# A change to a kernel

A Trainium2 kernel in raw Bass. Each change is traced through the code before it is run; then its result is given, and at the end why.

## The inputs

From the reference program:

~~~python
D_MODEL = 2048
BATCH = 1
SEQ = 256
DEPTH = 1
ATTN_HEAD_DIM = 64
D_ATTN = D_MODEL // 2
N_ATTN_HEADS = D_ATTN // ATTN_HEAD_DIM
ROT_DIM = ATTN_HEAD_DIM // 4
ROPE_THETA = 500000.0
DILATED_PATTERNS = ((128, 1), (512, 4), (2048, 16))
ATTN_BLOCK = 128
SSM_HEAD_DIM = 64
D_SSM = D_MODEL // 2
N_SSM_HEADS = D_SSM // SSM_HEAD_DIM
SSM_GROUPS = 4
SSM_STATE = 128
CONV_WIDTH = 4
SSD_CHUNK = 128
D_CONV = D_SSM + 2 * SSM_GROUPS * SSM_STATE
DT_MIN = 1e-3
DT_MAX = 1e-1
D_MIX = D_ATTN + D_SSM
D_IN = 3 * D_ATTN + D_SSM + D_CONV + N_SSM_HEADS
N_MEM = 256
N_CROSS_HEADS = 4
CROSS_HEAD_DIM = 128
D_CROSS = N_CROSS_HEADS * CROSS_HEAD_DIM
D_FF = 4 * D_MODEL
EPS = 1e-6
PLE_DIM = 256
RMS_EPS = 1e-6
N_HEADS = 16
QK_NOPE_DIM = 128
QK_ROPE_DIM = 64
V_HEAD_DIM = 128
QK_HEAD_DIM = QK_NOPE_DIM + QK_ROPE_DIM
Q_LORA_RANK = 768
KV_LORA_RANK = 512
ROPE_THETA_2 = 10000.0
Q_BLOCK = 128
D_RNN = D_MODEL
RNN_BLOCKS = 16
RNN_BLOCK_DIM = D_RNN // RNN_BLOCKS
LRU_C = 8.0
def setup_inputs(seed=0):
    out = dict(first_inputs(seed))
    for name, value in second_inputs(seed + 1).items():
        if name != "x":
            out[name + "_2"] = value
    return out
def setup_inputs(seed=0):
    import zlib
    import numpy as np
    out = dict(_drawn_inputs(seed))
    spreads = {}
    factors = {'g_q': 4.307,
     'g_k': 3.848,
     'g_attn_out': 3.756,
     'conv_b': 3.072,
     'g_ssm_out': 4.007,
     'g_cross': 8.0,
     'g_mem': 8.0,
     'g_cq': 8.0,
     'g_ck': 8.0,
     'g_mlp': 2.855,
     'b_gate_2': 62.296,
     'q_norm_2': 8.0,
     'kv_norm_2': 5.996,
     'conv_b_2': 41.584,
     'b_rg_a_2': 200.0,
     'b_rg_x_2': 64.0,
     'ple_norm_2': 200.0,
     'w_rg_a_2': 64.0,
     'w_rg_x_2': 7.306,
     'lru_lambda_2': 60.336,
     'ffn_norm_2': 8.0,
     'w_peer_q_2': 4.476,
     'peer_subkeys_2': 4.473,
     'peer_u_2': 4.93,
     'peer_v_2': 4.438,
     'p_2': 6.385,
     'w_ple_gate_2': 8.0,
     'w_ple_proj_2': 6.396}
    for name, (base, spread) in spreads.items():
        noise = np.random.default_rng([zlib.crc32(name.encode()), seed]).standard_normal(out[name].shape)
        drawn = base * np.exp(spread * noise) if base else spread * noise
        out[name] = jnp.asarray(drawn.astype(out[name].dtype))
    for name, factor in factors.items():
        out[name] = (out[name] * factor).astype(out[name].dtype)
    return out
~~~

## The kernel

This version passes the check below. Parts that the changes do not touch are left out, as marked.

~~~python
from contextlib import ExitStack
import numpy as np
import concourse.bass as bass
from concourse import mybir
F32 = mybir.dt.float32
U32 = mybir.dt.uint32
I32 = mybir.dt.int32
R32 = mybir.dt.float32r
ALU = mybir.AluOpType
ACT = mybir.ActivationFunctionType
AXX = mybir.AxisListType.X
NEG = -1e30
EPS = 1e-6
T = 256
# ... lines 15 to 35 left out
class Queue:
    def __init__(self, sem, chain):
        self.sem, self.chain, self.n, self.ops, self.seen = sem, chain, 0, [], {}
    def wait(self, toks):
        for t in toks:
# ... lines 41 to 46 left out
            if self.seen.get(key, 0) < v:
                self.seen[key] = v
                self.ops.append((0, sem, v))
# ... lines 50 to 57 left out
    def tok(self):
        return (self.sem, self.n, id(self))
# ... lines 60 to 70 left out
class Slot:
    def __init__(self, ap, sem):
        self.ap, self.sem, self.n, self.free = ap, sem, 0, None
        SLOTS.append(self)
    def fill(self, q, fn, *toks):
        q.wait([self.free, *toks])
        self.n += 16
        q.ops.append((2, fn, self.sem))
# ... lines 79 to 81 left out
        self.ap, self.free = ap, None
class Ring:
    def __init__(self, items):
        self.items, self.at = items, 0
    def next(self):
        self.at += 1
        return self.items[(self.at - 1) % len(self.items)]
def step(g):
    if g is not None:
        try:
            next(g)
        except StopIteration:
            pass
def drain(g):
    for _ in g:
        pass
def pipeline(gens):
    live = []
    gens = list(gens)
    while gens or live:
        if gens:
            live.append(gens.pop(0))
        for g in list(live):
            try:
                next(g)
            except StopIteration:
                live.remove(g)
        yield
def twice(g):
    for _ in g:
        step(g)
        yield
def build(nc, A, out):
    ctx = ExitStack()
    with ctx:
# ... lines 117 to 122 left out
        X = sb("X", [128, 16, T])
# ... lines 124 to 126 left out
        with nc.sbuf_tensor("BIG", [128, 20480], F32) as BIG:
# ... lines 128 to 134 left out
        TMP = sb("TMP", [128, 2, 1024])
        RS = sb("RS", [128, 2, T])
        SM = sb("SM", [128, 512])
        GT = sb("GT", [128, T])
        KEEP = sb("KEEP", [128, 4, T])
        RX, CX = KEEP[:, 2, :], KEEP[:, 3, :]
        PS = [ctx.enter_context(nc.psum_tensor(f"ps{i}", [128, 512], F32)) for i in range(8)]
        def con(name):
            o, n = co[name]
            return CON[:, o:o + n]
        def vec(name, i=0, n=1):
            o = vo[name][0] + i
            return VEC[:, o:o + n]
        PE = Queue(sem("s_pe"), False)
        V = Queue(sem("s_v"), True)
        S = Queue(sem("s_a"), True)
# ... lines 151 to 155 left out
        norm_bank = Bank(PS[3][:, :])
        score_banks = Ring([Bank(PS[4][:, :]), Bank(PS[5][:, :])])
        tr_bank = Bank(PS[6][:, :])
        out_bank = Bank(PS[7][:, :])
        tmp_free = [None, None]
        tmp_at = [0]
        rs_free = [None, None]
        rs_at = [0]
        def big(o, n):
            return BIG[:, o:o + n]
        def chunks(o, n):
            return BIG[:, o:o + n * T].rearrange("p (c t) -> p c t", t=T)
        def mm(o, l, r, start, stop, *toks, inc=False):
            return PE(lambda e: e.matmul(o, l, r, start=start, stop=stop, skip_group_check=True), *toks, inc=inc)
# ... lines 170 to 172 left out
        def act(o, i, f, *toks, bias=0.0, scale=1.0, acc=None):
            if acc is not None:
                return S(lambda e: e.activation(o, i, f, bias=bias, scale=scale, accum_out=acc), *toks)
            return S(lambda e: e.activation(o, i, f, bias=bias, scale=scale), *toks)
# ... lines 177 to 182 left out
        def tt(o, a, b, op, *toks):
            return V(lambda e: e.tensor_tensor(o, a, b, op), *toks)
# ... lines 185 to 190 left out
        def load(dst, src, name, q=None):
            s = Slot(dst, sem(name))
# ... lines 193 to 195 left out
        XQ = [Slot(X[:, 4 * i:4 * i + 4, :], sem(f"s_x{i}")) for i in range(4)]
# ... lines 197 to 203 left out
        def split(src, hi, lo, toks, war=None):
# ... lines 205 to 248 left out
        def dense(n, K, cw, a, evac, bg=None, parts=1):
            c = 0
            for _ in range(n):
                if parts > 1:
                    assert cw == 128
                b = None
                for u in range(parts):
                    p, t = take(K * cw)
                    for j in range(cw // 128):
                        if u == 0:
                            b = dense_banks.next()
                        x, k0 = (a[u], 0) if isinstance(a, list) else (a, u * K)
                        for k in range(K):
                            last = products(b.ap[:, 0:T], p, k * cw + j * 128, x, k0 + k, u == 0 and k == 0,
                                            u == parts - 1 and k == K - 1, t, b.free, end=(k == K - 1))
                        p.free = last
                        if u == parts - 1:
                            b.free = evac(c, b.ap[:, 0:T], last)
                            c += 1
                    step(bg)
            return last
        def dense_tok(n, K, cw, a, evac, bg=None, parts=1):
            for c in range(n):
                bs = [dense_banks.next() for _ in range(2)]
                for u in range(parts):
                    p, t = take(K * cw)
                    for i, b in enumerate(bs):
                        o = b.ap[:, 0:cw]
                        for k in range(K):
# ... lines 278 to 282 left out
                            last = mm(o, xl, wh, False, end, inc=(k == K - 1))
# ... lines 284 to 288 left out
        class Squares:
            def __init__(self, nch):
                self.nch, self.n, self.todo = nch, 0, []
            def add(self, src, m, *toks):
                i = tmp_at[0] % 2
                tmp_at[0] += 1
                sq = TMP[:, i, 0:m * T].rearrange("p (c t) -> p c t", t=T)
                a = act(sq, src, ACT.Square, *toks, tmp_free[i])
                self.todo.append((i, sq, m, a))
            def flush(self):
                for i, sq, m, a in self.todo:
                    for k in range(m):
                        self.last = mm(norm_bank.ap[:, 0:T], con("ones"), sq[:, k, :], self.n == 0,
                                       self.n == self.nch - 1, a, norm_bank.free, inc=(k == m - 1))
                        self.n += 1
                    tmp_free[i] = self.last
                self.todo = []
        def tmp():
# ... lines 307 to 314 stand in the diff
            sq = Squares(nch)
            for c0 in range(0, nch, 4):
                m = min(4, nch - c0)
                sq.add(src[:, c0:c0 + m, :], m, toks if len(toks) < nch else toks[c0:c0 + m])
                yield
                sq.flush()
            return sq
        def rms_steps(src, nch, dst, gain, n, toks, war=None, sq=None, keep=None, d0=0, scale=None):
            R = scale
            if R is None:
                if sq is None:
                    sq = yield from sums(src, nch, toks)
                sq.flush()
# ... lines 328 to 334 stand in the diff
                if keep is None:
                    i, buf = tmp()
                else:
                    i, buf = None, keep[:, c0:c0 + m, :]
                for c in range(m):
                    t = stt(buf[:, c, :], src[:, c0 + c, :], gain(c0 + c), R, ALU.mult, ALU.mult, toks,
                            war if i is None else tmp_free[i])
                if scale is None:
                    rs_free[r] = t
                t = dst.cut(buf[:, 0:m, :], d0 + c0, m, t, war)
                if i is not None:
                    tmp_free[i] = t
                c0 += m
                yield
        def rms(*args, **kw):
            drain(rms_steps(*args, **kw))
            return V.tok()
        def head_rstd(src, nch, per, n, toks, dst):
# ... lines 353 to 358 stand in the diff
                sq = TMP[:, i, :].rearrange("p (c t) -> p c t", t=T)
# ... lines 360 to 382 stand in the diff
                                        self.a.hi[:, c, :].bitcast(F32), ALU.mult, ALU.subtract, hi, self.war)
# ... lines 384 to 391 stand in the diff
            return tt(o, ps, RX, ALU.mult, *toks)
        def columns(row, c0):
            for i in range(2):
                p = tr(tr_bank.ap[:, i * 128:i * 128 + 128], row[:, i * 128:i * 128 + 128], V.tok(), tr_bank.free,
                       inc=(i == 1))
            tr_bank.free = vcopy(SM[:, c0:c0 + 2], tr_bank.ap[:, 0:256:128], p)
            return tr_bank.free
        def residual(c, ps, tok):
            xt[c] = tt(X[:, c, :], X[:, c, :], ps, ALU.add, tok)
            xn[0].add(c, xt[c])
            return xt[c]
        def residual_only(c, ps, tok):
# ... lines 404 to 410 stand in the diff
                v = stt(P.ap, b.ap, scale, mask, ALU.mult, ALU.add, t, P.free)
                b.free = v
                V(lambda e: e.tensor_reduce(den[:, 0:2], P.ap.rearrange("p (a k) -> p a k", a=2), AXX, ALU.max,
                                            negate=True))
                m = V.tok()
                for i in range(2):
                    a = act(P.ap[:, i * T:i * T + T], P.ap[:, i * T:i * T + T], ACT.Exp, m,
                            bias=den[:, i:i + 1], acc=den[:, 2 + i:3 + i])
            else:
                V(lambda e: e.tensor_reduce(den[:, 0:2], b.ap.rearrange("p (a k) -> p a k", a=2), AXX, ALU.max,
                                            negate=True), t)
                m = ts(den[:, 0:2], den[:, 0:2], scale, None, ALU.mult, None)
                for i in range(2):
                    a = act(P.ap[:, i * T:i * T + T], b.ap[:, i * T:i * T + T], ACT.Exp, m, P.free,
                            bias=den[:, i:i + 1], scale=scale, acc=den[:, 2 + i:3 + i])
                b.free = a
            recip(den[:, 4:6], den[:, 2:4], a)
# ... lines 428 to 435 stand in the diff
                       v, tr_bank.free, inc=(n == len(blocks) - 1))
            P.free = t
            w = 128 * len(blocks)
            a = scopy(PT.ap[:, 0:w], tr_bank.ap[:, 0:w], t, PT.free)
            tr_bank.free = a
            yield
            lo, hi = o.base_partition() if callable(o.base_partition) else o.base_partition, o.shape[0]
            ob = out_bank.ap[lo:lo + hi, 0:T]
            mm(ob, vl(0), PT.ap[:, 0:T], True, False, a, out_bank.free, otok)
            if causal:
                t = mm(out_bank.ap[lo:lo + hi, 128:T], vl(1), PT.ap[:, T:T + 128], False, True, inc=True)
            else:
                t = mm(ob, vl(1), PT.ap[:, T:2 * T], False, True, inc=True)
            PT.free = t
            out_bank.free = scopy(o, ob, t)
            yield
        class Buf:
            def __init__(self, ap):
                self.ap, self.free = ap, None
# ... lines 455 to 464 left out
        VT = big(4096, 2048).rearrange("p (i d) -> p i d", i=2)
        Z = chunks(6144, 8)
        XBC = chunks(8192, 16)
# ... lines 468 to 500 left out
        dense(16, 8, 128, h1, evac_qk, g_an, parts=2)
        drain(g_an)
        qkr = [None] * 16
        def norm_rope():
# ... lines 505 to 507 left out
            for c in range(16):
                b = score_banks.next()
                for j in range(2):
                    t = mm(b.ap[64 * j:64 * j + 64, 0:T], con("ident")[0:32, 2 * c + j:2 * c + j + 1].to_broadcast([32, 64]),
                           rb, True, True, t_r, b.free, inc=(j == 1))
                t = stt(QK[:, c, :], QK[:, c, :], vec("g_q" if c < 8 else "g_k"), b.ap[:, 0:T], ALU.mult, ALU.mult, t)
# ... lines 514 to 516 left out
                yield
                b = score_banks.next()
                p = mm(b.ap[:, 0:T], con("rot1"), QK[:, c, :], True, True, t, b.free, inc=True)
                rt = TMP[:, 1, 0:T]
                t = tt(rt, b.ap[:, 0:T], CS1[:, 1, :], ALU.mult, p, t_cs[0], tmp_free[1])
                b.free = t
                tt(QK[:, c, :], QK[:, c, :], CS1[:, 0, :], ALU.mult, p)
                qkr[c] = tt(QK[:, c, :], QK[:, c, :], rt, ALU.add)
                tmp_free[1] = qkr[c]
# ... lines 526 to 532 stand in the diff
            yield
        def before():
            yield from norm_rope()
            yield from mem_sums()
        g_nr = before()
        t_v = [None]
        def evac_v(i, c0, n, ps, tok):
# ... lines 540 to 546 stand in the diff
            c, lo = h // 2, 64 * (h % 2)
            q, k = QK[lo:lo + 64, c, :], QK[lo:lo + 64, 8 + c, :]
            def score(b, free):
                for i in range(2):
                    t = mm(b[:, i * T:i * T + T], q[:, i * 128:i * 128 + 128], k, True, True,
# ... lines 552 to 559 stand in the diff
        def evac_dt(c, ps, tok):
            t = tt(DT, ps[0:16, :], RX[0:16, :], ALU.mult, tok)
            t_dt[0] = ts(DT, DT, vec("dt_bias")[0:16, :], None, ALU.add, None)
            return t
        dense(1, 8, 128, h1, evac_dt, g_nr, parts=2)
        t_zs = [None] * 8
        t_xbc = [None] * 16
        CK = chunks(2048, 4)
        CV = big(3072, 1024).rearrange("p (i d) -> p i d", i=2)
        def log1p_exp(x, m, y, z, p, tok):
            ts(m, x, 0.0, None, ALU.max, None, tok)
            ts(y, x, -1.0, None, ALU.mult, None)
            t = tt(y, x, y, ALU.min)
            t = act(y, y, ACT.Exp, t)
            ts(z, y, 2.0, None, ALU.add, None, t)
            recip(z, z)
            tt(y, y, z, ALU.mult)
            tt(z, y, y, ALU.mult)
            ts(p, z, 1.0 / 17, None, ALU.mult, None)
            for d in (15, 13, 11, 9, 7, 5, 3):
                stt(p, p, 1.0 / d, z, ALU.add, ALU.mult)
            stt(p, p, 1.0, y, ALU.add, ALU.mult)
            return stt(x, p, 2.0, m, ALU.mult, ALU.add)
        DA = SM[0:16, 0:T]
        ACS = KEEP[0:16, 1, :]
        ACT_ = SM[:, 320:352].rearrange("p (i h) -> p i h", i=2)
        DTT = SM[:, 352:384].rearrange("p (i h) -> p i h", i=2)
        SSB = 14848
        CB = big(SSB, 256).rearrange("p (i l) -> p i l", i=2)
        EE = [big(SSB + 256 + 256 * i, 256) for i in range(2)]
        WW = [Buf(big(SSB + 768 + 256 * i, 256)) for i in range(2)]
        ECS = [Buf(big(SSB + 1280 + 128 * i, 128)) for i in range(2)]
        XW = Buf(SM[:, 384:448])
        PV = Buf(SM[:, 448:512])
        sst = [None] * 8
        def ssd_pre():
            xx = [TMP[0:16, i, j * T:j * T + T] for i in range(2) for j in range(2)]
            V.wait([tmp_free[0], tmp_free[1]])
            t = log1p_exp(DT, *xx, t_dt[0])
            tmp_free[0] = tmp_free[1] = t
            yield
            yield
            al = SM[0:16, 288:289]
            a = act(al, vec("a_log")[0:16, :], ACT.Exp, t)
            ts(DA, DT, al, -1.0, ALU.mult, ALU.mult, a)
            for i in range(2):
                V(lambda e, i=i: e.tensor_tensor_scan(ACS[:, i * 128:i * 128 + 128], con("ones")[0:16, :],
                                                      DA[:, i * 128:i * 128 + 128], 0.0, ALU.mult, ALU.add))
# ... lines 608 to 610 left out
            for src, dst in ((ACS, ACT_), (DT, DTT)):
                for i in range(2):
                    p = tr(tr_bank.ap[:, i * 16:i * 16 + 16], src[:, i * 128:i * 128 + 128], t, tr_bank.free,
                           inc=(i == 1))
# ... lines 615 to 626 left out
        def ssd_x(c0):
            while t_xbc[c0] is None or t_xbc[15] is None:
                yield
            yield
            for i in range(2):
                for c in range(c0, c0 + 4):
                    p = tr(tr_bank.ap[:, (c - c0) * 128:(c - c0) * 128 + 128], XBC[:, c, i * 128:i * 128 + 128],
                           t_xbc[c], tr_bank.free, inc=(c == c0 + 3))
                tr_bank.free = t_xst[0] = vcopy(XST[:, i, c0 * 128:c0 * 128 + 512], tr_bank.ap[:, :], p)
                yield
        t_acs, t_bt, t_xst = [None], [None], [None]
        cbt = [None]
        def ssd_head(h):
            g, c, lo = h // 4, h // 2, 64 * (h % 2)
            Bg, Cg = XBC[:, 8 + g, :], XBC[:, 12 + g, :]
            if h % 4 == 0:
                sb_ = score_banks.next()
                for i in range(2):
                    p = mm(sb_.ap[:, i * 128:i * 128 + 128], Bg[:, i * 128:i * 128 + 128],
                           Cg[:, i * 128:i * 128 + 128], True, True, sb_.free, t_xbc[8 + g], t_xbc[12 + g], inc=(i == 1))
                sb_.free = cbt[0] = tt(CB, sb_.ap[:, 0:T].rearrange("p (i l) -> p i l", i=2),
                                       con("triu").unsqueeze(1).to_broadcast([128, 2, 128]), ALU.mult, p)
            k = h % 2
            sb_ = score_banks.next()
            p = mm(sb_.ap[:, 0:T], con("ident")[0:16, h:h + 1].to_broadcast([16, 128]), ACS, True, True,
                   sb_.free, t_acs[0], inc=True)
            E_ = EE[k]
            for i in range(2):
                t = ts(E_[:, i * 128:i * 128 + 128], sb_.ap[:, i * 128:i * 128 + 128], ACT_[:, i, h:h + 1], 0.0,
                       ALU.subtract, ALU.min, p)
# ... lines 657 to 662 stand in the diff
                t = stt(WW[k].ap[:, i * 128:i * 128 + 128], E_[:, i * 128:i * 128 + 128], DTT[:, i, h:h + 1],
                        CB[:, i, :], ALU.mult, ALU.mult, WW[k].free)
            t = tt(ECS[k].ap, ECS[k].ap, Cg[:, 128:T], ALU.mult, t_xbc[12 + g])
            yield
            p = mm(tr_bank.ap[:, 0:64], BT[:, g * 128:g * 128 + 128], XW.ap, True, True, t_xw, t_bt[0], tr_bank.free, inc=True)
            XW.free = p
            a = scopy(PV.ap, tr_bank.ap[:, 0:64], p, PV.free)
            tr_bank.free = a
            yield
            ob = out_bank.ap[lo:lo + 64, 0:T]
            xs = XST[:, :, h * 64:h * 64 + 64]
            mm(ob[:, 0:128], xs[:, 0, :], WW[k].ap[:, 0:128], True, True, t, t_xst[0], out_bank.free)
            mm(ob[:, 128:T], xs[:, 1, :], WW[k].ap[:, 128:T], True, False)
            p = mm(ob[:, 128:T], PV.ap, ECS[k].ap, False, True, a, inc=True)
            WW[k].free = ECS[k].free = PV.free = p
            y = XBC[lo:lo + 64, c, :]
            t = stt(y, y, vec("d_skip", c)[lo:lo + 64, :], ob, ALU.mult, ALU.add, p)
            out_bank.free = t
            sst[c] = tt(Z[lo:lo + 64, c, :], Z[lo:lo + 64, c, :], y, ALU.mult, t_zs[c])
            yield
        def head_norm(src, toks, g):
            rb = SM[0:4, 0:T]
            t_r = head_rstd(src, 4, 1, 128, toks, rb)
            yield
            for c in range(4):
                b = score_banks.next()
                t = mm(b.ap[:, 0:T], con("ident")[0:4, c:c + 1].to_broadcast([4, 128]), rb, True, True, t_r, b.free,
                       inc=True)
                b.free = stt(src[:, c, :], src[:, c, :], vec(g), b.ap[:, 0:T], ALU.mult, ALU.mult, t)
                yield
        t_attn, t_memcut, ckt = [None], [None], [None] * 4
        mxa = Act(bigr(4096, 8), bigr(0, 8))
        mxs = Act(bigr(16384, 8), bigr(18432, 8))
        def mixers():
            yield from g_nr
            yield from ssd_pre()
            APT[0].free = [tmp_free[0], tmp_free[1]]
            yield from pipeline(attn(h) for h in range(16))
            tmp_free[1] = [tmp_free[1], APT[0].free]
            t_attn[0] = [PE.tok(), S.tok()]
# ... lines 703 to 721 stand in the diff
                                 [sst[2 * g + 1]], t_memcut, d0=2 * g)
        g_bg = mixers()
        def evac_z(c, ps, tok):
            t = scaled(Z[:, c, :], ps, tok)
            if c % 4 == 3:
                z = act(Z[:, c - 3:c + 1, :], Z[:, c - 3:c + 1, :], ACT.Silu, t)
                for j in range(c - 3, c + 1):
                    t_zs[j] = z
            return t
        dense(8, 8, 128, h1, evac_z, g_bg, parts=2)
        ctok = [None] * 16
        def conv(dst, ps, w, b, tok):
            t_ps = scaled(CX, ps, tok)
            t = ts(dst, CX, w(3), b, ALU.mult, ALU.add)
# ... lines 736 to 748 left out
        late = []
        for c in range(17):
            if c < 16:
                late.append(act(mh.hi[:, c, :], MEM[:, c, :], ACT.Identity, t_mem, t_hfree, scale=vec("g_mem", c)))
            if c:
                mh.tok[c - 1] = stt(mh.lo[:, c - 1, :], MEM[:, c - 1, :], vec("g_mem", c - 1),
                                    mh.hi[:, c - 1, :].bitcast(F32), ALU.mult, ALU.subtract, late[c - 1], t_hfree)
        t_memcut[0] = V.tok()
        assert t_attn[0] is not None
        def evac_ck(c, ps, tok):
            ckt[c] = tt(CK[:, c, :], ps, KEEP[:, 0, :], ALU.mult, tok, t_attn[0])
            return ckt[c]
        dense(4, 8, 128, mh, evac_ck, twice(g_bg), parts=2)
        t_cv = [None]
        def evac_cv(i, c0, n, ps, tok):
            t_cv[0] = act(CV[:, i, c0:c0 + n], ps, ACT.Identity, tok, t_rm[0], scale=SM[:, 291 + i:292 + i])
            return t_cv[0]
# ... lines 766 to 772 stand in the diff
        def evac_cq(c, ps, tok):
            cqt[0] = scaled(CQ[:, c, :], ps, tok)
            return cqt[0]
        t_hfree = dense(4, 8, 128, hc, evac_cq, parts=2)
        drain(head_norm(CQ, [cqt[0]], "g_cq"))
        t_cqn = V.tok()
        CP = [Buf(big(4096 + 512 * i, 512)) for i in range(3)]
        CPT = Buf(big(5632, 512))
        cot = [None] * 4
        def cross(h):
            def score(b, free):
                for i in range(2):
                    t = mm(b[:, i * T:i * T + T], CQ[:, h, i * 128:i * 128 + 128], CK[:, h, :], True, True,
                           t_cqn, t_ckn[0], free, inc=(i == 1))
                return t
            den = SM[:, 256 + 8 * (h % 4):264 + 8 * (h % 4)]
# ... lines 789 to 791 left out
        drain(pipeline(cross(h) for h in range(4)))
# ... lines 793 to 814 left out
        CKV, KR, C_Q = chunks(8192, 4), chunks(9216, 1), chunks(9472, 6)
# ... lines 816 to 821 left out
        MASK = Slot(con("mask"), sem("s_mask"))
# ... lines 823 to 829 left out
        c2t = {}
        LOW = BIG[:, 8192:8192 + 11 * T].rearrange("p (c t) -> p c t", t=T)
        def evac_low(c, ps, tok):
            c2t[c] = scaled(LOW[:, c, :], ps, tok, t_bfree)
            return c2t[c]
        dense(11, 8, 128, hn, evac_low, parts=2)
        xrt = [None] * 16
        ytk = [None] * 16
        def evac_xr(c, ps, tok):
            V.wait([t_bfree])
            t_ps, xrt[c] = conv(XR[:, c, :], ps, lambda j: vec("conv_w2", 4 * c + j), vec("conv_b2", c), tok)
            return t_ps
        RA = BIG[:, 17664:18688].rearrange("p (c t) -> p c t", t=T)
        RI = BIG[:, 18688:19712].rearrange("p (c t) -> p c t", t=T)
        RM = TMP[:, 0, :].rearrange("p (c t) -> p c t", t=T)
        def rglru():
            t_prev = None
# ... lines 847 to 852 stand in the diff
                    mm(bk.ap[:, 0:T], WRG[:, c * 128:c * 128 + 128], XR[:, c, :], True, True, t_rg, xrt[c], bk.free)
                    p = mm(bk.ap[:, T:2 * T], WRG[:, 2048 + c * 128:2048 + c * 128 + 128], XR[:, c, :], True, True,
                           inc=True)
                    a = act(RA[:, j, :], bk.ap[:, 0:T], ACT.Sigmoid, p, t_prev, bias=vec("b_a", c))
                    a = act(RI[:, j, :], bk.ap[:, T:2 * T], ACT.Sigmoid, p, bias=vec("b_x", c))
                    bk.free = a
                    t = ts(RA[:, j, :], RA[:, j, :], NSP[:, c:c + 1], None, ALU.mult, None, a)
                    yield
                t = tt(RI, RI, XR[:, c0:c0 + 4, :], ALU.mult)
                a = act(RM, RA, ACT.Tanh, t, tmp_free[0], scale=-1.0)
                a = act(RA, RA, ACT.Exp, t)
                yield
                sq = TMP[:, 1, :].rearrange("p (c t) -> p c t", t=T)
# ... lines 866 to 878 left out
        dense(16, 8, 128, hn, evac_xr, g_rg, parts=2)
# ... lines 880 to 890 left out
        dense(16, 8, 128, hn, evac_yr, g_rg, parts=2)
# ... lines 892 to 899 left out
        dense(16, 8, 128, hn, evac_gate(GR, 16), parts=2)
        t_hfree = dense(16, 8, 128, hn, evac_gate(GA_, 0), parts=2)
        ys = hs_act()
        for c in range(0, 16, 4):
            ys.cut(YR[:, c:c + 4, :], c, 4, ym[c], t_hfree)
        t_yfree = V.tok()
        def rope2(buf, tok):
            bk = score_banks.next()
            p = mm(bk.ap[:, 0:T], con("rot2"), buf, True, True, tok, bk.free, inc=True)
            rt = TMP[:, 1, 0:T]
            t = tt(rt, bk.ap[:, 0:T], CS1[:, 1, :], ALU.mult, p, tmp_free[1], t_trig)
            bk.free = t
            tt(buf, buf, CS1[:, 0, :], ALU.mult, p)
# ... lines 913 to 928 stand in the diff
        V2 = [HF[:, 1, 2048:4096], big(4096, 2048)]
        qt2 = {}
        qpt = [None] * 8
        def evac_uq(c, ps, tok):
            if c < 16:
                qt2[c] = scopy(QN[:, c, :], ps, tok, xo[0])
                return qt2[c]
            qt2[c] = scopy(QP[:, c - 16, :], ps, tok, t_yo)
            return qt2[c]
        t_uq = dense(24, 6, 128, cqs, evac_uq)
# ... lines 939 to 946 left out
        def evac_v2(i, c0, n, ps, tok):
            v2t[0] = scopy(V2[i][:, c0:c0 + n], ps, tok, t_yo, t_uq)
            return v2t[0]
        dense_tok(8, 4, 256, cks, evac_v2)
        MP = [Buf(big(6144, 512)), Buf(big(6656, 512)), Buf(big(7168, 512))]
        t_ckfree = PE.tok()
        MPT = Buf(TMP[:, 0, 0:384])
        mot = [None] * 16
        def mla(h):
            lo = 64 * (h % 2)
            def score(b, free):
                for i in range(2):
# ... lines 959 to 965 stand in the diff
                V.wait([t_mask])
            if h == 0:
                MPT.free = tmp_free[0]
            den = SM[:, 256 + 8 * (h % 4):264 + 8 * (h % 4)]
            yield from softmax_head(MP[h % 3], MPT, den, score, 192.0 ** -0.5, con("mask"), True,
                                    lambda kt: V2[kt][:, h * 128:h * 128 + 128], QN[:, h, :], v2t[0])
            mot[h] = S.tok()
        g_ml = pipeline(mla(h) for h in range(16))
        drain(g_ml)
        tmp_free[0] = MPT.free
# ... lines 976 to 986 left out
        dense(16, 8, 128, os_, evac_ao, parts=2)
        xn[0] = Normed("ffn_norm", PE.tok())
        dense(16, 8, 128, mix, residual, parts=2)
# ... lines 990 to 1006 left out
        gs = Ring([Slot(big(12288 + 2048 * i, 2048), sem(f"s_r{i}")) for i in range(4)])
        def scoring():
# ... lines 1009 to 1022 left out
            for g in range(4):
                while pqt[4 * g + 3] is None:
                    yield
                for i in range(2):
                    bk = score_banks.next()
# ... lines 1028 to 1053 left out
        def route(i, h):
            while sct[i][h // 2] is None:
                yield
            V.wait([sct[i][h // 2], tmp_free[0]])
# ... lines 1058 to 1090 left out
        late = [False]
        def values(i, h, t):
            g, d, den = part(i, h)
            stt(g, g, den[:, 1:2], d, ALU.mult, ALU.mult, t)
            for k in range(16 * h, 16 * h + 16):
                s, t = gather(A["peer_v"], i, k)
                if k == 0:
                    t = ts(ACC[:, i, :], s.ap, GA[:, i, 0:1], None, ALU.mult, None, t, t_hfree)
                else:
                    t = stt(ACC[:, i, :], s.ap, GA[:, i, k:k + 1], ACC[:, i, :], ALU.mult, ALU.add, t)
                s.free = acct[i] = t
                yield
        def part(i, h):
            n = 384 + 2 * (8 * i + h)
            return GA[:, i, 16 * h:16 * h + 16], DOT[:, i, 16 * h:16 * h + 16], SM[:, n:n + 2]
        def experts():
            work = [(i, h) for h in range(8) for i in range(2)]
            routes, ready = chain(work), []
            for i, h in work:
                while ext[i][h] is None:
                    if sct[i][h // 2] is None:
                        yield
                    else:
                        step(routes)
                g, d, den = part(i, h)
# ... lines 1116 to 1127 stand in the diff
            for head in ready:
                yield from values(*head)
        def chain(work):
            for i, h in work:
                yield from route(i, h)
        g_sc, g_ex = scoring(), experts()
        def beside():
            while True:
                step(g_sc)
                step(g_ex)
                yield
        t_hfree = dense(16, 8, 128, hp, evac_pq, beside(), parts=2)
        drain(g_sc)
        t_pqfree = [PE.tok(), S.tok()]
        late[0] = True
# ... lines 1143 to 1152 left out
        for n, _ in enumerate(g_ex):
# ... lines 1154 to 1156 left out
        for c0 in range(0, 16, 2):
            bk = score_banks.next()
# ... lines 1159 to 1174 left out
        sq = Squares(16)
        dense(16, 8, 128, hg, evac_pg, parts=2)
# ... lines 1177 to 1191 left out
        def _(e):
            SP.play(e)
        @block.gpsimd
        def _(e):
            G.play(e)
        @block.scalar
        def _(e):
            S.play(e)
        @block.vector
        def _(e):
            V.play(e)
        @block.tensor
        def _(e):
# ... lines 1205 to 1243 left out
def kernel(**inp):
# ... lines 1245 to 1302 left out
    vec = {
# ... lines 1304 to 1325 left out
~~~

## The check

Each version is built for the chip and then run in the instruction-level simulator with its race detector on. The run must end, and the outputs must be finite and agree with the reference within bounds. A version can fail by a data race, a semaphore race, a deadlock, NaN or inf, wrong values, a read of memory that it has not written, or a refusal by the build. The simulator fills memory that was never written with NaN and refuses most reads of bytes that still belong to an earlier tile.

## Change 1, to the kernel above

~~~diff
--- before.py
+++ after.py
@@ -307,8 +307,8 @@
             i = tmp_at[0] % 2
             tmp_at[0] += 1
             return i, TMP[:, i, :].rearrange("p (c t) -> p c t", t=T)
-        def rstd(sq, dst, n, *war):
-            a = act(dst, norm_bank.ap[:, 0:T], ACT.Sqrt, sq.last, *war, bias=con("eps"), scale=1.0 / n)
+        def rstd(last, dst, n, *war):
+            a = act(dst, norm_bank.ap[:, 0:T], ACT.Sqrt, last, *war, bias=con("eps"), scale=1.0 / n)
             norm_bank.free = a
             recip(dst, dst, a)
         def sums(src, nch, toks):
@@ -328,7 +328,7 @@
                 r = rs_at[0] % 2
                 rs_at[0] += 1
                 R = RS[:, r, :]
-                rstd(sq, R, n, rs_free[r])
+                rstd(sq.last, R, n, rs_free[r])
             c0 = 0
             while c0 < nch:
                 m = min(1 if c0 == 0 else 3 if c0 == 1 else 4, nch - c0)
@@ -353,6 +353,7 @@
             rows = nch * per
             name, w = ("sel2", 30) if per == 2 else ("sel1", 3)
             sel = con(name)
+            bk = score_banks.next()
             for c0 in range(0, nch, 4):
                 i = tmp_at[0] % 2
                 tmp_at[0] += 1
@@ -360,23 +361,34 @@
                 a = act(sq, src[:, c0:c0 + 4, :], ACT.Square, toks, tmp_free[i])
                 for k in range(4):
                     c = c0 + k
-                    p = mm(norm_bank.ap[0:rows, 0:T], sel[:, w - per * c:w - per * c + rows], sq[:, k, :],
-                           c == 0, c == nch - 1, a, norm_bank.free, inc=(k == 3))
+                    p = mm(bk.ap[0:rows, 0:T], sel[:, w - per * c:w - per * c + rows], sq[:, k, :],
+                           c == 0, c == nch - 1, a, bk.free, inc=(k == 3))
                 tmp_free[i] = p
-            a = act(dst, norm_bank.ap[0:rows, 0:T], ACT.Sqrt, p, bias=con("eps")[0:rows, :], scale=1.0 / n)
-            norm_bank.free = a
+            a = act(dst, bk.ap[0:rows, 0:T], ACT.Sqrt, p, bias=con("eps")[0:rows, :], scale=1.0 / n)
+            bk.free = a
             return recip(dst, dst, a)
         class Normed:
             def __init__(self, gain, war, a=None):
                 self.a, self.gain, self.war = a or hs_act(), gain, war
-                self.sq, self.late = Squares(16), []
+                self.late, self.n, self.todo, self.free = [], 0, [], [list(tmp_free)] * 8
             def add(self, c, tok, m=1):
                 for j in range(c, c + m):
                     hi = act(self.a.hi[:, j, :], X[:, j, :], ACT.Identity, tok, self.war, scale=vec(self.gain, j))
                     self.low()
                     self.late.append((j, hi))
-                self.sq.flush()
-                self.sq.add(X[:, c:c + m, :], m, tok)
+                while len(self.todo) > 2 or sum(q[2] for q in self.todo) + m > 8:
+                    self.flush()
+                s = c % 8
+                sq = TMP[:, s // 4, s % 4 * T:(s % 4 + m) * T].rearrange("p (c t) -> p c t", t=T)
+                self.todo.append((s, sq, m, act(sq, X[:, c:c + m, :], ACT.Square, tok, self.free[s:s + m])))
+            def flush(self):
+                s, sq, m, a = self.todo.pop(0)
+                for k in range(m):
+                    self.n += 1
+                    self.last = mm(norm_bank.ap[:, 0:T], con("ones"), sq[:, k, :], self.n == 1, self.n == 16, a,
+                                   norm_bank.free, inc=(k == m - 1))
+                for k in range(s, s + m):
+                    self.free[k] = self.last
             def low(self):
                 for c, hi in self.late:
                     self.a.tok[c] = stt(self.a.lo[:, c, :], X[:, c, :], vec(self.gain, c),
@@ -384,8 +396,10 @@
                 self.late = []
             def done(self):
                 self.low()
-                self.sq.flush()
-                rstd(self.sq, RX, 2048, V.tok())
+                while self.todo:
+                    self.flush()
+                tmp_free[0] = tmp_free[1] = self.last
+                rstd(self.last, RX, 2048, V.tok())
                 return self.a
         xn = [None]
         def scaled(o, ps, *toks):
@@ -404,7 +418,7 @@
             xt[c] = tt(X[:, c, :], X[:, c, :], ps, ALU.add, tok)
             return xt[c]
         xt = [t_x[c // 4] for c in range(16)]
-        def softmax_head(P, PT, den, score, scale, mask, causal, vl, o, otok):
+        def softmax_head(P, PT, den, score, scale, mask, causal, vl, o, otok, ahead=2):
             b = score_banks.next()
             t = score(b.ap, b.free)
             if mask is not None:
@@ -428,8 +442,8 @@
             for i in range(2):
                 n = 128 if causal and i == 0 else T
                 v = ts(P.ap[:, i * T:i * T + n], P.ap[:, i * T:i * T + n], den[:, 4 + i:5 + i], None, ALU.mult, None)
-            yield
-            yield
+            for _ in range(ahead):
+                yield
             blocks = [(0, 0), (1, 0), (1, 1)] if causal else [(0, 0), (1, 0), (0, 1), (1, 1)]
             for n, (i, k) in enumerate(blocks):
                 t = tr(tr_bank.ap[:, n * 128:n * 128 + 128], P.ap[:, i * T + k * 128:i * T + k * 128 + 128],
@@ -526,7 +540,7 @@
                 yield
         def mem_sums():
             sq = yield from sums(MEM, 16, [t_mem])
-            rstd(sq, KEEP[:, 0, :], 2048)
+            rstd(sq.last, KEEP[:, 0, :], 2048)
             yield
             yield
             t_rm[0] = columns(KEEP[:, 0, :], 291)
@@ -540,7 +554,7 @@
             t_v[0] = act(VT[:, i, c0:c0 + n], ps, ACT.Identity, tok, t_rv[0], scale=SM[:, 289 + i:290 + i])
             return t_v[0]
         dense_tok(4, 4, 256, h1, evac_v, twice(g_nr), parts=4)
-        AP_ = [Buf(big(14848 + 512 * i, 512)) for i in range(3)]
+        AP_ = [Buf(big(o, 512)) for o in (12288, 14848, 15360, 15872)]
         APT = [Buf(TMP[:, 1, 512:896])]
         atok = [None] * 8
         def attn(h):
@@ -552,8 +566,8 @@
                            qkr[c], qkr[8 + c], free, inc=(i == 1))
                 return t
             den = SM[:, 256 + 8 * (h % 4):264 + 8 * (h % 4)]
-            yield from softmax_head(AP_[h % 3], APT[0], den, score, 1.0, con("mask"), True,
-                                    lambda kt: VT[:, kt, h * 64:h * 64 + 64], q, t_v[0])
+            yield from softmax_head(AP_[h % 4], APT[0], den, score, 1.0, con("mask"), True,
+                                    lambda kt: VT[:, kt, h * 64:h * 64 + 64], q, t_v[0], 3)
             atok[c] = S.tok()
         DT = GT[0:16, :]
         t_dt = [None]
@@ -657,6 +671,7 @@
             a = act(ECS[k].ap, sb_.ap[:, 128:T], ACT.Exp, t, ECS[k].free)
             sb_.free = a
             a = act(E_, E_, ACT.Exp, t)
+            yield
             t_xw = ts(XW.ap, XST[:, 0, h * 64:h * 64 + 64], E_[:, 127:128], DTT[:, 0, h:h + 1], ALU.mult, ALU.mult, a,
                       XW.free, t_xst[0])
             for i in range(2):
@@ -703,19 +718,13 @@
             yield from rms_steps(QT, 8, mxa, lambda c: vec("g_attn", c), 1024, t_attn, t_attn)
             yield from ssd_b()
             yield from ssd_x(0)
-            for g in range(4):
-                if g == 2:
-                    yield from ssd_x(4)
-                yield from pipeline(ssd_head(h) for h in range(4 * g, 4 * g + 4))
-                while t_memcut[0] is None:
-                    yield
-                if g:
-                    yield from ssm_norm(g - 1)
+            yield from pipeline(ssd_head(h) for h in range(8))
+            yield from ssd_x(4)
+            while t_memcut[0] is None:
+                yield
+            yield from pipeline([ssm_norm(0), *(ssd_head(h) for h in range(8, 12)), ssm_norm(1),
+                                 *(ssd_head(h) for h in range(12, 16)), ssm_norm(2)])
             yield from ssm_norm(3)
-            while ckt[3] is None:
-                yield
-            yield from head_norm(CK, ckt, "g_ck")
-            t_ckn[0] = V.tok()
         t_ckn = [None]
         def ssm_norm(g):
             yield from rms_steps(Z[:, 2 * g:2 * g + 2, :], 2, mxs, lambda c: vec("g_ssm", 2 * g + c), 256,
@@ -766,7 +775,10 @@
         t_hfree = dense_tok(2, 4, 256, mh, evac_cv, twice(g_bg), parts=4)
         drain(g_bg)
         xn[0] = Normed("g_cross", t_hfree)
-        t_mx = dense(16, 8, 128, [mxa, mxs], residual, parts=2)
+        g_ck = head_norm(CK, ckt, "g_ck")
+        t_mx = dense(16, 8, 128, [mxa, mxs], residual, g_ck, parts=2)
+        drain(g_ck)
+        t_ckn[0] = V.tok()
         hc = xn[0].done()
         CQ = chunks(0, 4)
         cqt = [None]
@@ -847,6 +859,7 @@
             for c0 in range(0, 16, 4):
                 while xrt[c0 + 3] is None:
                     yield
+                yield
                 for j in range(4):
                     c = c0 + j
                     bk = score_banks.next()
@@ -913,16 +926,20 @@
             t = tt(buf, buf, rt, ALU.add)
             tmp_free[1] = t
             return t
-        t_kr = rope2(KR[:, 0, :], c2t[10])
         cqs = Act(bigr(4096, 6), bigr(4096 + 6 * T, 6))
-        rms(C_Q, 6, cqs, lambda c: vec("q_norm", c), 768, [c2t[10]], t_yfree)
         cks = Act(bigr(4096 + 12 * T, 4), bigr(9472, 4))
-        rms(CKV, 4, cks, lambda c: vec("kv_norm", c), 512, [c2t[10]], V.tok())
+        t_kr = [None]
+        def low_norms():
+            yield from rms_steps(C_Q, 6, cqs, lambda c: vec("q_norm", c), 768, [c2t[10]], t_yfree)
+            yield from rms_steps(CKV, 4, cks, lambda c: vec("kv_norm", c), 512, [c2t[10]], V.tok())
+            t_kr[0] = rope2(KR[:, 0, :], c2t[10])
         xo = [None]
         def evac_yo(c, ps, tok):
             xo[0] = tt(XR[:, c, :], GR[:, c, :], ps, ALU.mult, tok, gtok[16 + c])
             return xo[0]
-        t_yo = dense(16, 8, 128, ys, evac_yo, parts=2)
+        g_low = low_norms()
+        t_yo = dense(16, 8, 128, ys, evac_yo, g_low, parts=2)
+        drain(g_low)
         QN = GR
         QP = HF[:, 0, 0:2048].rearrange("p (c t) -> p c t", t=T)
         K2 = HF[:, :, :].rearrange("p a b -> p (a b)")[:, 2048:6144].rearrange("p (c t) -> p c t", t=T)
@@ -959,7 +976,7 @@
                     mm(b[:, i * T:i * T + T], QN[:, h, i * 128:i * 128 + 128], K2[:, h, :], True, False,
                        qt2[h], k2t[h], free, v2t[0])
                     t = mm(b[:, i * T:i * T + T], QP[lo:lo + 64, h // 2, i * 128:i * 128 + 128],
-                           KR[lo:lo + 64, 0, :], False, True, qpt[h // 2], t_kr, inc=(i == 1))
+                           KR[lo:lo + 64, 0, :], False, True, qpt[h // 2], t_kr[0], inc=(i == 1))
                 return t
             if h < 3:
                 MP[h].free = t_ckfree
@@ -1116,12 +1133,14 @@
                 a = act(g, g, ACT.Exp, ext[i][h], acc=den[:, 0:1])
                 for k in range(16):
                     dot(i, 16 * h + k)
-                    step(routes)
+                    if not late[0] or k % 4:
+                        step(routes)
                     yield
                 t = act(d, d, ACT.Gelu_apprx_tanh, V.tok())
                 while late[0] and ready:
-                    for _ in values(*ready.pop(0)):
-                        step(routes)
+                    for n, _ in enumerate(values(*ready.pop(0))):
+                        if n % 2:
+                            step(routes)
                         yield
                 recip(den[:, 1:2], den[:, 0:1], a)
                 ready.append((i, h, t))
~~~

### Trace

1. The hunks, in order.
 - `rstd` takes a token in place of a Squares object. `rms_steps` and `mem_sums` follow.
 - `head_rstd` accumulates in a score bank (ps4/ps5) instead of `norm_bank` (ps3).
 - `Normed` keeps its own queue of squares in eight 256-column slots of TMP, with `self.free` and `flush`.
 - `softmax_head` gains `ahead`. `attn` uses 3, and `AP_` has a fourth buffer at BIG 12288.
 - `ssd_head` gets a new `yield` after the two Exp activations. It touches EE, WW, ECS, XW, PV and CB.
 - `mixers` runs heads 0 to 7 in one pipeline, then heads 8 to 15 mixed with `ssm_norm`. The CK norm moves out.
 - `g_ck` runs beside the residual `dense`.
 - `rglru` has one more yield.
 - `low_norms` runs beside `evac_yo`, and `t_kr` becomes a list.
 - The expert loops step `routes` less often.

2. `head_rstd`: can another user take the same score bank while it accumulates? It takes `bk` and finishes at `bk.free = a` with no yield in between. The first matmul waits for `bk.free`. With per 2 and 16 chunks, 32 rows fit the bank. Closed by `bk.free = a`.

3. `Normed` slots: is a square overwritten before its matmul is emitted? With m=1, `while len(self.todo) > 2` leaves at most three entries after the append. At c=8 (slot 0) the entry c=0 has therefore been flushed and `self.free[0]` holds its PE token. With m=4, the sum test keeps at most 8 slots queued, so the third call flushes the first entry. `[list(tmp_free)] * 8` shares one list, but `self.free[k] = self.last` replaces elements and does not mutate it. Closed.

4. `g_ck` beside the residual `dense`: `head_rstd` writes TMP while `Normed` holds an older `tmp_free`. Does a square collide with it? With parts=2, the first `step(bg)` comes after u=0 of c=0, and all of `head_rstd` is emitted there. The first `add` follows u=1. Its Square waits for the V token of the residual, which waits for the PE token of u=1, emitted behind the `head_rstd` matmuls. The Trainium skill's TensorE page says that matmuls start and complete in program order, so the TMP reads are over. Besides constants, the later steps of `g_ck` touch only score banks, SM and CK. `drain(g_ck)` precedes `done()` and `t_ckn[0]`.

5. `attn` with `ahead=3`: head h scores at tick h and transposes at tick h+3, where `P.free = t` is set. Head h+4 reuses `AP_[h % 4]` at tick h+4, with the token already present. APT: head h emits its output matmuls at tick h+4 before head h+1's copy, because `pipeline` steps older generators first. What else lies at 12288? The declaration of XST is left out. If XST starts there, its `vcopy` waits for transposes that stand behind the attention transposes on PE. No fault is shown here.

6. `ssd_head` now has four working steps. Head h, started at tick h, does:
 - step 1, tick h: `a = act(ECS[k].ap, sb_.ap[:, 128:T], ACT.Exp, t, ECS[k].free)` and Exp on `E_`;
 - step 2, tick h+1: XW, WW, and `tt(ECS[k].ap, ECS[k].ap, Cg...)`;
 - step 3, tick h+2: the BT matmul and the copy to PV;
 - step 4, tick h+3: the output matmuls, the last reading `ECS[k].ap`, then `WW[k].free = ECS[k].free = PV.free = p`.
 Before the change the output step was at tick h+2, ahead of head h+2's first step in the same tick.

7. Each buffer against that timetable, with k = h % 2.
 - EE: read by V at tick h+1 and rewritten by V at tick h+2. Closed.
 - WW: written at tick h+1 and read at h+3. Head h+2 writes at h+3, after the older head's step 4. Closed by the fresh `WW[k].free`.
 - XW: written at h+1, freed at h+2. Head h+1 writes at h+2, afterwards. Closed.
 - PV: written at h+2, freed at h+3. Head h+1 writes at h+3, afterwards. Closed.
 - CB: head 3 reads it at tick 4 before head 4 rewrites it at tick 4, both on V. Closed.
 - ECS: written at tick h and read by PE at tick h+3, while head h+2 writes the same buffer at tick h+2.

8. Trace ECS[0] with heads 0 and 2 in `pipeline(ssd_head(h) for h in range(8))`.
 - Tick 0: S writes exp for head 0. `ECS[0].free` is None.
 - Tick 1: V multiplies ECS[0] by Cg.
 - Tick 2: head 0 emits the PV copy on S (its token is head 0's `a`). Head 1 runs step 2. Head 2 runs step 1 and emits the Exp into ECS[0], waiting for its own V token `t` and for `ECS[0].free`, still None.
 - Tick 3: head 0 emits `mm(ob[:, 128:T], PV.ap, ECS[k].ap, False, True, a, inc=True)`.
 So head 2's write is emitted before head 0's read, with no token for that read.

9. Could any other wait order the two? Head 0's matmuls wait for V's step-2 token `t`, `t_xst[0]`, `out_bank.free` and `a`. `a` names the PV copy, which stands before head 2's Exp on S, so it does not cover that Exp. PE's other work in tick 2 after the PV copy is head 2's broadcast matmul, and its `sb_.free` also comes from an earlier score use. V first waits for head 2's Exp results in head 2's step 2, emitted at tick 3 after head 0's matmuls. Outside work may sit between some ticks, but `twice` and `drain` run ticks back to back, and the pattern repeats for every h with a head h+2 alongside. In the other direction, the Exp waits for V's `ts`, S's previous instruction and the stale free token, and none of them covers that read. S writes and PE reads ECS[0] unordered. If the write lands first, head 0 takes head 2's unmultiplied exponentials.

10. The mixed pipeline of heads 8 to 15 repeats the fault, less often where an `ssm_norm` sits between heads. Order of `ssd_x`: heads 0 to 7 use XST columns 0 to 511 from `ssd_x(0)`, and `ssd_x(4)` comes before head 8. Sound.

11. `low_norms`: cks.lo at 9472 overlays C_Q. The argument `V.tok()` is evaluated after the first `rms_steps` ends, so C_Q has been read. `drain(g_low)` precedes the `cqs` matmuls, and `t_kr[0]` is set before `mla`. `rglru` and the expert loops only shift emission. No fault found there.

12. Ranking: the only fault found is ECS. The extra stage lengthens its life to four ticks while it still has two buffers and is written in step 1. The write by ScalarE and the read by TensorE have no ordering semaphore, so the race detector should meet this in the first SSD heads, before outputs are compared. Wrong values would be the consequence in any schedule where the write wins. The forecast is a data race.

Verdict before the run: it fails with a data race (chance of passing: 4 in 100).

### Result

The version failed with a data race.

~~~text
RaceCondition: Single-core race (core 0)
WRITE(BIG) without proper synchronization with prior op READ(BIG) which is PE instruction #2573, but this WRITE is only synchronized with PE instructions through #2546.
Prior Instruction I-20027 :  PE Matmult wait:S[s_a]>=221 out=[dt.float32@ps7_set+128:[[512, 64], [1, 128]]] in=[dt.float32@BIG_set+16128:[[20480, 128], [1, 128]], dt.float32@SM_set+448:[[512, 128], [1, 64]]] start_tensor_calc=False stop_tensor_calc=True tile_size=(128, 64) tile_position=(0, 0)  update:S[s_pe]++1
Current Instruction I-4375 : ACT Activation wait:S[s_a]>=221 out=[dt.float32@BIG_set+16128:[[20480, 128], [1, 128]]] in=[dt.float32@ps4_set+128:[[512, 128], [1, 128]], 0, 1, 0] func=ActivationFunctionType.Exp  update:S[s_a]++1
~~~

## Trying a fix

Steps 8 and 9 found this fault. `BIG_set+16128` is ECS[0]. PE #2573 is the final output matmul of an even head, also reading `SM_set+448`, PV. I-4375 is the Exp two heads later; it waits only for `s_a` 221 and covers PE through #2546.

~~~diff
--- before.py
+++ after.py
@@ -669,8 +669,8 @@
                 t = ts(E_[:, i * 128:i * 128 + 128], sb_.ap[:, i * 128:i * 128 + 128], ACT_[:, i, h:h + 1], 0.0,
                        ALU.subtract, ALU.min, p)
-            a = act(ECS[k].ap, sb_.ap[:, 128:T], ACT.Exp, t, ECS[k].free)
-            sb_.free = a
             a = act(E_, E_, ACT.Exp, t)
             yield
+            t_ecs = act(ECS[k].ap, sb_.ap[:, 128:T], ACT.Exp, t, ECS[k].free)
+            sb_.free = t_ecs
             t_xw = ts(XW.ap, XST[:, 0, h * 64:h * 64 + 64], E_[:, 127:128], DTT[:, 0, h:h + 1], ALU.mult, ALU.mult, a,
                       XW.free, t_xst[0])
@@ -678,5 +678,5 @@
                 t = stt(WW[k].ap[:, i * 128:i * 128 + 128], E_[:, i * 128:i * 128 + 128], DTT[:, i, h:h + 1],
                         CB[:, i, :], ALU.mult, ALU.mult, WW[k].free)
-            t = tt(ECS[k].ap, ECS[k].ap, Cg[:, 128:T], ALU.mult, t_xbc[12 + g])
+            t = tt(ECS[k].ap, ECS[k].ap, Cg[:, 128:T], ALU.mult, t_ecs, t_xbc[12 + g])
             yield
             p = mm(tr_bank.ap[:, 0:64], BT[:, g * 128:g * 128 + 128], XW.ap, True, True, t_xw, t_bt[0], tr_bank.free, inc=True)
~~~

ECS is now first written at tick h+3 for head h+2, after head h's step 4 has set `ECS[k].free`; the product waits for `t_ecs`. The new risk is the score bank, held until step 2. The older head's step 2 frees it before the next head takes a bank, even where `h % 4 == 0` takes two. No space is added. A second fault in later parts, unreached by the first run, remains the main doubt. Chance of passing: 87 in 100.

The patched version passed the check.

The pass confirms that the ECS race is gone, in the simulator only: the patched version was not run on a chip. The patch cures the fault, since the next Exp into a slot is now emitted after the older head's read and waits for it. It gives up the early ECS Exp: the Exp and the product are now emitted in the same step, and the score bank is held one tick longer. Heads 8 to 15 use the same mended lines. The words "waits only for `s_a` 221" above are too strong: that is the wait printed on the instruction, and the code also makes the Exp wait for V's token `t`, which does not cover PE #2573 either.

## Why change 1 failed

Deciding rule, from the code and the message: where nothing else orders a buffer's last read before its next write, the free token of that read must exist when the write is emitted, because a wait takes in only the token it is given at that moment.

Before the change, head h's output step stood at tick h+2, and `pipeline` steps older generators first. The token for the read was therefore set before head h+2 emitted its Exp in the same tick.

A chip can be harmed: the Trainium skill's architecture page says engines run in parallel and unsynchronised access to the same memory is a real hazard.

The trace in hindsight. Steps 6 to 9 decided it: they hold against the code and the message.

Step 5 rested partly on the unprinted place of XST ("If XST starts there"). Step 12's "first SSD heads" is likely, as the message names no head. The patched version keeps `Normed`, `AP_`, `g_ck` and `low_norms` as the trace judged them and passes, so the simulator has no objection there; that settles nothing about a chip. Step 10's repetition among heads 8 to 15 is not shown by the result, since the message reports one pair and names no head.

To carry over. When a stage is added to a software pipeline, recount for each rotating buffer the tick at which its free token is set and the tick at which the next user of that slot is emitted. A buffer written in the first stage and read in the last needs a cure, such as more copies, a later first write, an earlier last read or another ordering wait, when the token would come later than that reuse and no queue order or other wait puts the read before the write.
